# A change to a kernel

A Trainium2 kernel in Tile. Each change is traced through the code before it is run; then its result is given, and at the end why.

## The inputs

From the reference program:

~~~python
D_MODEL = 2048
BATCH = 1
SEQ = 256
DEPTH = 2
GRID_W = 64
POOL_WINDOWS = (2, 4, 8, 16)
POOL_GROUPS = 4
POOL_GROUP_W = D_MODEL // 16
POOL_W = POOL_GROUPS * POOL_GROUP_W
ATT_HEAD_DIM = 128
ATT_HEADS = (D_MODEL - POOL_W) // ATT_HEAD_DIM
ATT_KV_HEADS = 4
ATT_GROUP = ATT_HEADS // ATT_KV_HEADS
Q_W = ATT_HEADS * ATT_HEAD_DIM
KV_W = ATT_KV_HEADS * ATT_HEAD_DIM
Q_BLOCK = 128
ROPE_THETA = 10000.0
AB_IN_W = POOL_W + Q_W + 2 * KV_W
AB_OUT_W = POOL_W + Q_W
MLSTM_HEADS = 8
MLSTM_HEAD_DIM = D_MODEL // MLSTM_HEADS
MLSTM_W = MLSTM_HEADS * MLSTM_HEAD_DIM
MLSTM_CHUNK = 64
C_IN_W = 4 * MLSTM_W + 4 * MLSTM_HEADS
FORGET_BIAS = 3.0
D_FF = 5632
CONV_WIDTH = 3
NORM_EPS = 1e-6
kernel_name = "hybrid_pool_gqa_mlstm_convffn_encoder"
_drawn_inputs = setup_inputs
def setup_inputs(seed: int = 0) -> dict:
    key = jax.random.key(seed)
    ks = jax.random.split(key, 20)
    n_even = (DEPTH + 1) // 2
    n_odd = DEPTH // 2
    f32 = jnp.float32
    def dense(k, shape, fan_in):
        return jax.random.normal(k, shape, f32) * (fan_in ** -0.5)
    def gain(k, shape):
        return 1.0 + 0.02 * jax.random.normal(k, shape, f32)
    x = jax.random.normal(ks[0], (BATCH, SEQ, D_MODEL), f32)
    norm_mix = gain(ks[1], (DEPTH, D_MODEL))
    norm_ffn = gain(ks[2], (DEPTH, D_MODEL))
    w_in_ab = dense(ks[3], (n_even, D_MODEL, AB_IN_W), D_MODEL)
    pool_w = dense(ks[4], (n_even, POOL_GROUPS, POOL_GROUP_W, POOL_GROUP_W), POOL_GROUP_W)
    pool_scale = gain(ks[5], (n_even, POOL_W))
    q_norm = gain(ks[6], (n_even, ATT_HEAD_DIM))
    k_norm = gain(ks[7], (n_even, ATT_HEAD_DIM))
    w_out_ab = dense(ks[8], (n_even, AB_OUT_W, D_MODEL), AB_OUT_W)
    w_in_c = dense(ks[9], (n_odd, D_MODEL, C_IN_W), D_MODEL)
    gate_base = jnp.array([0.0, FORGET_BIAS, 0.0, FORGET_BIAS], f32)[None, :, None]
    b_gate_c = (gate_base + 0.1 * jax.random.normal(ks[10], (n_odd, 4, MLSTM_HEADS), f32)).reshape(
        n_odd, 4 * MLSTM_HEADS
    )
    h_norm_c = gain(ks[11], (n_odd, MLSTM_W))
    w_out_c = dense(ks[12], (n_odd, MLSTM_W, D_MODEL), MLSTM_W)
    w_up = dense(ks[13], (DEPTH, D_MODEL, 2 * D_FF), D_MODEL)
    conv_w = dense(ks[14], (DEPTH, CONV_WIDTH, 2 * D_FF), CONV_WIDTH)
    conv_b = 0.02 * jax.random.normal(ks[15], (DEPTH, 2 * D_FF), f32)
    w_down = dense(ks[16], (DEPTH, D_FF, D_MODEL), D_FF)
    return {
        "x": x,
        "norm_mix": norm_mix,
        "norm_ffn": norm_ffn,
        "w_in_ab": w_in_ab,
        "pool_w": pool_w,
        "pool_scale": pool_scale,
        "q_norm": q_norm,
        "k_norm": k_norm,
        "w_out_ab": w_out_ab,
        "w_in_c": w_in_c,
        "b_gate_c": b_gate_c,
        "h_norm_c": h_norm_c,
        "w_out_c": w_out_c,
        "w_up": w_up,
        "conv_w": conv_w,
        "conv_b": conv_b,
        "w_down": w_down,
    }
def setup_inputs(seed=0):
    import zlib
    import numpy as np
    out = dict(_drawn_inputs(seed))
    spreads = {}
    factors = {'pool_scale': 4.151,
     'q_norm': 8.0,
     'k_norm': 8.0,
     'h_norm_c': 23.05,
     'norm_ffn': 3.138,
     'conv_b': 3.208}
    for name, (base, spread) in spreads.items():
        noise = np.random.default_rng([zlib.crc32(name.encode()), seed]).standard_normal(out[name].shape)
        drawn = base * np.exp(spread * noise) if base else spread * noise
        out[name] = jnp.asarray(drawn.astype(out[name].dtype))
    for name, factor in factors.items():
        out[name] = (out[name] * factor).astype(out[name].dtype)
    return out
~~~

## The kernel

This version passes the check below.

~~~python
from contextlib import ExitStack
import numpy as np
import concourse.bass as bass
import concourse.tile as tile
from concourse import mybir
from concourse._compat import with_exitstack
F32 = mybir.dt.float32
F32R = mybir.dt.float32r
AF = mybir.ActivationFunctionType
ALU = mybir.AluOpType
AX = mybir.AxisListType
PSUM = bass.MemoryType.PSUM
P = 128
D = 2048
S = 256
KT = D // P
GRID_W = 64
THETA = 10000.0
EPS = 1e-6
HD = 128
HEADS = 12
KVH = 4
GROUP = HEADS // KVH
WINDOWS = (2, 4, 8, 16)
MH = 8
MD = 256
DFF = 5632
FT = DFF // P
FCH = [8, 8, 8, 8, 8, 4]
CH = 8
NEG = -1.0e30
ATT_PARTS = [[4 + h for h in range(8)], [0, 1, 2, 3], [4 + h for h in range(8, 12)]]
ML_PARTS = [list(range(12)), list(range(12, 16))]
C_GAIN = 0
C_ID = 64
C_ONE = C_ID + P
C_CONV = C_ONE + P
C_PSC = C_CONV + 2 * 88 * 4
C_HN = C_PSC + 4
NC_ALL = C_HN + 16
A_QN = 0
A_COS = A_QN + 512
A_PW = A_COS + 512
A_INV = A_PW + 512
NC_ATT = A_INV + 1024
M_MSK = 0
M_BG = M_MSK + 512
NC_ML = M_BG + 32
class Stream:
    def __init__(self, nc, wpool, spool, srcs, load_ahead, split_ahead):
        self.nc, self.wpool, self.spool, self.srcs = nc, wpool, spool, srcs
        self.la, self.sa = load_ahead, split_ahead
        self.w, self.hl = {}, {}
        self.n_load = self.n_split = self.at = 0
    def _load(self):
        i = self.n_load
        w = self.wpool.tile([P, CH * P], F32, tag="w", name=f"w{i}")
        self.nc.sync.dma_start(w, self.srcs[i])
        self.w[i] = w
        self.n_load += 1
    def _split(self):
        i = self.n_split
        w = self.w.pop(i)
        hl = self.spool.tile([P, 2, CH * P], F32R, tag="hl", name=f"hl{i}")
        self.nc.scalar.copy(hl[:, 0, :], w)
        self.nc.vector.tensor_sub(hl[:, 1, :], w, hl[:, 0, :].bitcast(F32))
        self.hl[i] = hl
        self.n_split += 1
    def ahead(self, i):
        n = len(self.srcs)
        while self.n_load < min(n, i + self.la + 1):
            if self.n_load >= self.n_split + self.la - self.sa + 1:
                self._split()
            self._load()
        while self.n_split < min(n, i + self.sa + 1):
            self._split()
    def next(self):
        i = self.at
        self.ahead(i)
        self.at += 1
        return self.hl.pop(i)
class Weave:
    def __init__(self):
        self.t, self.q = 0.0, []
    def add(self, gen, delay=0.0):
        e = [self.t + delay, gen]
        self.q.append(e)
        return e
    def _run(self, e):
        try:
            e[0] = self.t + next(e[1])
        except StopIteration:
            self.q.remove(e)
    def tick(self, dt):
        self.t += dt
        for e in self.q:
            if e[0] <= self.t:
                self._run(e)
                break
    def until(self, done):
        while self.q and not done():
            e = min(self.q, key=lambda e: e[0])
            self.t = max(self.t, e[0])
            self._run(e)
@with_exitstack
def trunk(ctx: ExitStack, tc: tile.TileContext, xT, call, catt, cml, wgate, weights, out):
    nc = tc.nc
    v, a, g, pe = nc.vector, nc.scalar, nc.gpsimd, nc.tensor
    def pool(name, bufs, **kw):
        return ctx.enter_context(tc.tile_pool(name=name, bufs=bufs, **kw))
    cp = pool("const", 1)
    xp = pool("xres", 1)
    actp = pool("act", 1)
    wp = pool("wraw", 6)
    sp = pool("wsplit", 4)
    smp = pool("small", 2)
    sm1 = pool("small1", 1)
    mmp = pool("mm", 2, space=PSUM)
    psp = pool("ps", 4, space=PSUM)
    cst = cp.tile([P, NC_ALL], F32, tag="call", name="cst")
    a.dma_start(cst[:, :C_CONV], call[:, :C_CONV])
    x = xp.tile([P, KT, S], F32, tag="x", name="x")
    st = Stream(nc, wp, sp, weights, 5, 2)
    for i in range(4):
        nc.sync.dma_start(x[:, 4 * i : 4 * i + 4, :], xT[:, 4 * i : 4 * i + 4, :])
        st.n_load < 3 and st._load()
    a.dma_start(cst[:, C_CONV:], call[:, C_CONV:])
    wv = Weave()
    ident = cst[:, C_ID : C_ID + P]
    ones = cst[:, C_ONE : C_ONE + P]
    def gain(n, k):
        c = C_GAIN + n * KT + k
        return cst[:, c : c + 1]
    def mm(out_, lhsT, rhs, start, stop):
        pe.matmul(out_, lhsT, rhs, start=start, stop=stop, skip_group_check=True)
    def rsqrt(ss, n, scale, name):
        t = smp.tile([P, n], F32, tag=f"rv{n}", name=f"rv_{name}")
        v.tensor_scalar(t, ss, scale, EPS, ALU.mult, ALU.add)
        y = smp.tile([P, n], F32, tag=f"ry{n}", name=f"ry_{name}")
        g.tensor_tensor(y, t, mhalf[:, :n], ALU.pow)
        e = smp.tile([P, n], F32, tag=f"re{n}", name=f"re_{name}")
        v.tensor_mul(e, y, y)
        v.tensor_mul(e, e, t)
        v.tensor_scalar(e, e, -0.5, 1.5, ALU.mult, ALU.add)
        v.tensor_mul(e, e, y)
        return e
    mhalf = cp.tile([P, 8], F32, tag="mhalf", name="mhalf")
    v.memset(mhalf, -0.5)
    class Norm:
        def __init__(self, n):
            self.n = n
            self.xx = actp.tile([P, KT, 2, S], F32R, tag="A", name=f"xx{n}")
            self.acc = sm1.tile([P, S], F32, tag="acc", name=f"acc{n}")
            self.done = 0
        def add(self, k, cnt):
            n = self.n
            for j in range(k, k + cnt):
                a.activation(self.xx[:, j, 0, :], x[:, j, :], AF.Copy, scale=gain(n, j))
                v.scalar_tensor_tensor(
                    self.xx[:, j, 1, :], x[:, j, :], gain(n, j),
                    self.xx[:, j, 0, :].bitcast(F32), ALU.mult, ALU.subtract)
                if self.done == 0:
                    a.activation(self.acc, x[:, j, :], AF.Square)
                else:
                    sq = smp.tile([P, S], F32, tag="sq", name=f"sq{n}_{j}")
                    a.activation(sq, x[:, j, :], AF.Square)
                    g.tensor_add(self.acc, self.acc, sq)
                self.done += 1
        def finish(self):
            n = self.n
            pt = psp.tile([P, 512], F32, tag="ps", name=f"nps{n}")
            for t in range(2):
                mm(pt[:, t : t + 1], self.acc[:, t * P : t * P + P], ones[:, 0:1], True, True)
            self.rcol = rsqrt(pt[:, 0:2], 2, 1.0 / D, f"n{n}")
            yield 2.5
            dg = smp.tile([P, 2, P], F32, tag="sq", name=f"dg{n}")
            for t in range(2):
                v.tensor_scalar_mul(dg[:, t, :], ident, self.rcol[:, t : t + 1])
            yield 1.0
            pr = psp.tile([P, 512], F32, tag="ps", name=f"npr{n}")
            mm(pr[:, 0:S], ones, dg.rearrange("p a b -> p (a b)"), True, True)
            self.R = sm1.tile([P, S], F32, tag="R", name=f"R{n}")
            v.tensor_copy(self.R, pr[:, 0:S])
        def finish_now(self):
            for _ in self.finish():
                pass
    def stat_group(act, kts, name):
        ps = mmp.tile([P, 2, 2, S], F32, tag="mm", name=name)
        stat_part(ps, act, kts, True, True)
        return ps
    def stat_part(ps, act, kts, first, last):
        n = len(kts)
        hl = None
        for i, k in enumerate(kts):
            if i % 4 == 0:
                hl = st.next()
            src = act(k)
            for m in range(2):
                c = ((i % 4) * 2 + m) * P
                mm(ps[:, m].rearrange("p a b -> p (a b)"), hl[:, 0, c : c + P],
                   src.rearrange("p a b -> p (a b)"), first and i == 0, False)
                mm(ps[:, m, 1, :], hl[:, 1, c : c + P], src[:, 0, :], False, last and i == n - 1)
            wv.tick(0.645)
    def mov_group(act, name):
        ps = mmp.tile([P, 2, 512], F32, tag="mm", name=name)
        hl = None
        for k in range(KT):
            if k % 2 == 0:
                hl = st.next()
            src = act(k)
            c = (k % 2) * 512
            for t in range(2):
                xh, xl = src[:, 0, t * P : t * P + P], src[:, 1, t * P : t * P + P]
                mm(ps[:, t, :], xh, hl[:, 0, c : c + 512], k == 0, False)
                mm(ps[:, t, :], xh, hl[:, 1, c : c + 512], False, False)
                mm(ps[:, t, :], xl, hl[:, 0, c : c + 512], False, k == KT - 1)
            wv.tick(1.29)
        return ps
    def gather(tp, ps, name):
        tb = tp.tile([P, 2, S], F32, tag="tb", name=f"tb_{name}")
        a.copy(tb, ps[:, :, 1, :])
        v.tensor_add(tb, ps[:, :, 0, :], tb)
        return tb
    def bc(ap, n):
        return ap.unsqueeze(1).to_broadcast([ap.shape[0], n, ap.shape[1]])
    def out_proj(cat, norm, tp, name, parts, ready):
        pss = [mmp.tile([P, 2, 2, S], F32, tag="mm", name=f"op{name}_{i}") for i in range(2)]
        for i, kts in enumerate(parts):
            ready(i)
            for ps in pss:
                stat_part(ps, cat, kts, i == 0, i == len(parts) - 1)
        for d2 in range(KT // 2):
            ps = pss[d2] if d2 < 2 else stat_group(cat, sum(parts, []), f"op{name}_{d2}")
            u = gather(tp, ps, f"op{name}_{d2}")
            xs = x[:, 2 * d2 : 2 * d2 + 2, :]
            g.tensor_add(xs, xs, u)
            norm.add(2 * d2, 2)
    def attention_layer(norm, nxt):
        with ExitStack() as es:
            def lp(name, bufs):
                return es.enter_context(tc.tile_pool(name=name, bufs=bufs, reuse_waits="tile"))
            kp, tp, t1p = lp("att_c", 1), lp("att_t", 2), lp("att_1", 1)
            kc = tp.tile([P, A_PW], F32, tag="rot", name="katt")
            a.dma_start(kc, catt[:, :A_PW])
            catb = [actp.tile([P, 8, 2, S], F32R, tag=f"B{i}", name=f"cat{i}") for i in range(2)]
            def cat(k):
                return catb[k // 8][:, k % 8]
            tab = kp.tile([P, 4, 2, P], F32, tag="tab", name="tab")
            for i in range(4):
                gn = kc[:, A_QN + i * P : A_QN + (i + 1) * P]
                tr = kc[:, A_COS + (i % 2) * 2 * P : A_COS + (i % 2 + 1) * 2 * P]
                g.tensor_mul(tab[:, i], tr.rearrange("p (t d) -> p t d", t=2), bc(gn, 2))
            def block(ps, ti, dst, name):
                rot = tp.tile([P, 2, 512], F32, tag="rot", name=f"rot_{name}")
                q0s, t2s = [], []
                for t in range(2):
                    q0 = tp.tile([P, 512], F32, tag="q0", name=f"q0_{name}{t}")
                    a.activation(q0, ps[:, t, :], AF.Copy, scale=norm.rcol[:, t : t + 1])
                    g.tensor_mul(rot[:, t, :].rearrange("p (h d) -> p h d", h=4),
                                 q0.rearrange("p (h d) -> p h d", h=4), bc(tab[:, ti, t], 4))
                    t2 = t1p.tile([P, 512], F32, tag=f"qt2{t}", name=f"qt2_{name}{t}")
                    q4 = q0.rearrange("p (h a b c) -> p h a b c", h=4, a=2, b=2)
                    o4 = t2.rearrange("p (h a b c) -> p h a b c", h=4, a=2, b=2)
                    gs = tab[:, ti + 1, t].rearrange("p (a b c) -> p a b c", a=2, b=2)
                    for b in range(2):
                        gb = gs[:, :, b, :].unsqueeze(1).to_broadcast([P, 4, 2, 32])
                        v.tensor_mul(o4[:, :, :, b, :], q4[:, :, :, 1 - b, :], gb)
                    q0s.append(q0)
                    t2s.append(t2)
                for t in range(2):
                    (g, v)[t].tensor_add(rot[:, t, :], rot[:, t, :], t2s[t])
                for t in range(2):
                    g.tensor_mul(q0s[t], q0s[t], q0s[t])
                yield 4.0
                ss = smp.tile([P, 8], F32, tag="qss", name=f"qss_{name}")
                def scales():
                    for t in range(2):
                        v.tensor_reduce(ss[:, 4 * t : 4 * t + 4], q0s[t].rearrange("p (h d) -> p h d", h=4),
                                        AX.X, ALU.add)
                    return rsqrt(ss, 8, 1.0 / HD, f"q{name}")
                rq = None
                if name == "k":
                    rq = scales()
                    yield 4.0
                    for t in range(2):
                        r4 = rot[:, t, :].rearrange("p (h d) -> p h d", h=4)
                        v.tensor_mul(r4, r4, rq[:, 4 * t : 4 * t + 4].unsqueeze(2).to_broadcast([P, 4, P]))
                    yield 2.5
                for h2 in range(2):
                    tr = psp.tile([P, 2, S], F32, tag="ps", name=f"tr_{name}{h2}")
                    for h in range(2):
                        for t in range(2):
                            c = (2 * h2 + h) * P
                            pe.transpose(tr[:, h, t * P : t * P + P], rot[:, t, c : c + P], ident)
                    d = dst(h2)
                    a.copy(d[:, 0], tr)
                    v.tensor_sub(d[:, 1], tr, d[:, 0].bitcast(F32))
                    if rq is None:
                        rq = scales()
                    yield 0.6
                return rq
            def head(h, qt, hh, kt, vt, rq):
                kv = h // GROUP
                sc = psp.tile([P, 2, S], F32, tag="ps", name=f"sc{h}")
                for t in range(2):
                    q_h = qt[:, 0, hh, t * P : t * P + P]
                    q_l = qt[:, 1, hh, t * P : t * P + P]
                    mm(sc[:, t, :], q_h, kt[:, 0, kv, :], t == 0, False)
                    mm(sc[:, t, :], q_h, kt[:, 1, kv, :], False, False)
                    mm(sc[:, t, :], q_l, kt[:, 0, kv, :], False, t == 1)
                mx = smp.tile([P, 2], F32, tag="mx", name=f"mx{h}")
                v.tensor_reduce(mx, sc, AX.X, ALU.max)
                sl = rq[:, :, h % 4]
                v.scalar_tensor_tensor(mx, mx, -1.0, sl, ALU.mult, ALU.mult)
                pr = tp.tile([P, 2, S], F32, tag="pr", name=f"pr{h}")
                sm = smp.tile([P, 2], F32, tag="sm", name=f"sm{h}")
                for t in range(2):
                    a.activation(pr[:, t, :], sc[:, t, :], AF.Exp, bias=mx[:, t : t + 1], scale=sl[:, t : t + 1],
                                 accum_out=sm[:, t : t + 1])
                v.reciprocal(sm, sm)
                for t in range(2):
                    a.activation(pr[:, t, :], pr[:, t, :], AF.Copy, scale=sm[:, t : t + 1])
                yield 5.0
                tr = psp.tile([P, 2, S], F32, tag="ps", name=f"ptr{h}")
                for s_ in range(2):
                    for t in range(2):
                        pe.transpose(tr[:, s_, t * P : t * P + P], pr[:, t, s_ * P : s_ * P + P], ident)
                pt = tp.tile([P, 2, 2, S], F32R, tag="pt", name=f"pt{h}")
                a.copy(pt[:, 0], tr)
                v.tensor_sub(pt[:, 1], tr, pt[:, 0].bitcast(F32))
                yield 3.5
                while "v" not in done:
                    yield 1.0
                ov = psp.tile([P, 2, S], F32, tag="ps", name=f"ov{h}")
                for s_ in range(2):
                    v_h = vt[:, 0, s_, kv * P : kv * P + P]
                    v_l = vt[:, 1, s_, kv * P : kv * P + P]
                    mm(ov[:, 0, :], v_h, pt[:, 0, s_, :], s_ == 0, False)
                    mm(ov[:, 0, :], v_h, pt[:, 1, s_, :], False, False)
                    mm(ov[:, 0, :], v_l, pt[:, 0, s_, :], False, s_ == 1)
                c = cat(4 + h)
                a.copy(c[:, 0, :], ov[:, 0, :])
                v.tensor_sub(c[:, 1, :], ov[:, 0, :], c[:, 0, :].bitcast(F32))
                done.add(h)
            def xx(k):
                return norm.xx[:, k]
            done = set()
            kt = kp.tile([P, 2, 4, S], F32R, tag="kt", name="kt")
            vt = kp.tile([P, 2, 2, 512], F32R, tag="vt", name="vt")
            def k_block(ps):
                fin = norm.finish()
                yield next(fin)
                yield from block(ps, 2, lambda h2: kt[:, :, 2 * h2 : 2 * h2 + 2, :], "k")
                yield from fin
            def q_block(ps, qb, gap):
                qt = [tp.tile([P, 2, 2, S], F32R, tag="qt", name=f"qt{qb}{i}") for i in range(2)]
                rq = yield from block(ps, 0, lambda h2: qt[h2], f"q{qb}")
                rs = smp.tile([P, 8], F32, tag="rs", name=f"rs{qb}")
                v.tensor_scalar_mul(rs, rq, HD ** -0.5)
                rs = rs.rearrange("p (t h) -> p t h", t=2)
                for hh in range(4):
                    wv.add(head(qb * 4 + hh, qt[hh // 2], hh % 2, kt, vt, rs), 1.0 + gap * hh)
            def pool_group(ps, g2):
                if g2 == 0:
                    pw = tp.tile([P, 4, P], F32, tag="rot", name="pw")
                    a.dma_start(pw.rearrange("p g d -> p (g d)"), catt[:, A_PW : A_PW + 512])
                    inv = tp.tile([P, 4, S], F32, tag="rot", name="inv")
                    a.dma_start(inv.rearrange("p g d -> p (g d)"), catt[:, A_INV:])
                    pool_c.extend((pw, inv))
                pw, inv = pool_c
                u = gather(tp, ps, f"pool{g2}")
                v.tensor_mul(u, u, bc(norm.R, 2))
                yield 0.6
                mss = []
                for j in range(2):
                    gi = 2 * g2 + j
                    w = WINDOWS[gi]
                    eng = (v, g)[gi == 2]
                    pad = tp.tile([P, S + 16], F32, tag="q0", name=f"pad{gi}")
                    g.memset(pad, 0.0)
                    g.tensor_copy(pad[:, 8 : 8 + S], u[:, j, :])
                    n, ln = 1, S + 16
                    cur = pad
                    while n < w:
                        nx = t1p.tile([P, S + 16], F32, tag=("w", f"qt2{j}")[n.bit_length() % 2],
                                      name=f"w{gi}_{n}")
                        ln -= n
                        eng.tensor_add(nx[:, :ln], cur[:, :ln], cur[:, n : n + ln])
                        cur, n = nx, 2 * n
                    o = 8 - w // 2
                    ms = tp.tile([P, S], F32, tag="pr", name=f"ms{gi}")
                    eng.tensor_mul(ms, cur[:, o : o + S], inv[:, gi])
                    eng.tensor_sub(ms, ms, u[:, j, :])
                    mss.append(ms)
                    yield 1.0
                yield 3.0
                py = psp.tile([P, 2, S], F32, tag="ps", name=f"py{g2}")
                for j in range(2):
                    gi = 2 * g2 + j
                    mm(py[:, j, :], pw[:, gi, :], mss[j], True, True)
                    ys = tp.tile([P, S], F32, tag="pr", name=f"ys{gi}")
                    a.activation(ys, py[:, j, :], AF.Copy, scale=cst[:, C_PSC + gi : C_PSC + gi + 1])
                    c = cat(gi)
                    a.copy(c[:, 0, :], ys)
                    v.tensor_sub(c[:, 1, :], ys, c[:, 0, :].bitcast(F32))
                done.add(f"pool{g2}")
            wv.add(k_block(mov_group(xx, "kproj")), 1.0)
            wv.add(q_block(mov_group(xx, "qproj0"), 0, 5.5))
            ps = mov_group(xx, "vproj")
            vf = tp.tile([P, 2, 512], F32, tag="rot", name="vf")
            for t in range(2):
                a.activation(vf[:, t, :], ps[:, t, :], AF.Copy, scale=norm.rcol[:, t : t + 1])
            a.copy(vt[:, 0], vf)
            v.tensor_sub(vt[:, 1], vf, vt[:, 0].bitcast(F32))
            done.add("v")
            for qb in (1, 2):
                wv.add(q_block(mov_group(xx, f"qproj{qb}"), qb, (5.5, 4.5)[qb - 1]))
            pool_c = []
            for g2 in range(2):
                wv.add(pool_group(stat_group(xx, list(range(KT)), f"pool{g2}"), g2))
            need = [set(range(8)), {"pool0", "pool1"}, set(range(8, 12))]
            def ready(i):
                wv.until(lambda: need[i] <= done)
            out_proj(cat, nxt, tp, "0", ATT_PARTS, ready)
    def mlstm_layer(norm, nxt):
        with ExitStack() as es:
            def lp(name, bufs):
                return es.enter_context(tc.tile_pool(name=name, bufs=bufs, reuse_waits="tile"))
            kp, tp, t1p = lp("ml_c", 1), lp("ml_t", 2), lp("ml_1", 1)
            kc = kp.tile([P, NC_ML], F32, tag="kc", name="kml")
            a.dma_start(kc, cml)
            wgf = t1p.tile([P, KT, 32], F32, tag="vf", name="wgf")
            a.dma_start(wgf, wgate)
            wg = t1p.tile([P, KT, 2, 32], F32R, tag="at", name="wg")
            a.copy(wg[:, :, 0, :], wgf)
            v.tensor_sub(wg[:, :, 1, :], wgf, wg[:, :, 0, :].bitcast(F32))
            identr = kp.tile([P, P], F32R, tag="identr", name="identr")
            a.copy(identr, ident)
            catb = [actp.tile([P, 8, 2, S], F32R, tag=f"B{i}", name=f"mcat{i}") for i in range(2)]
            def cat(k):
                return catb[k // 8][:, k % 8]
            def xx(k):
                return norm.xx[:, k]
            def gates():
                ps = psp.tile([P, 2, 2, 32], F32, tag="ps", name="gps")
                for k in range(KT):
                    src = norm.xx[:, k]
                    for t in range(2):
                        xh, xl = src[:, 0, t * P : t * P + P], src[:, 1, t * P : t * P + P]
                        first = k == 0 and t == 0
                        mm(ps[:, t].rearrange("p a b -> p (a b)"), xh,
                           wg[:, k].rearrange("p a b -> p (a b)"), first, False)
                        mm(ps[:, t, 1, :], xl, wg[:, k, 0, :], False, k == KT - 1)
                gb = kp.tile([P, 2, 32], F32, tag="gb", name="gb")
                a.copy(gb, ps[:, :, 1, :])
                v.tensor_add(gb, ps[:, :, 0, :], gb)
                gp = kp.tile([P, 2, 2, 40], F32, tag="gp", name="gp")
                v.memset(gp, 0.0)
                bg = kc[:, M_BG : M_BG + 32].rearrange("p (d i h) -> p d i h", d=2, i=2)
                for t in range(2):
                    g4 = gb[:, t, :].rearrange("p (d i h) -> p d i h", d=2, i=2)
                    for i in range(2):
                        for d in range(2):
                            v.scalar_tensor_tensor(
                                gp[:, t, i, d * 32 : d * 32 + 8], g4[:, d, i, :], norm.rcol[:, t : t + 1],
                                bg[:, d, i, :], ALU.mult, ALU.add)
                rows = psp.tile([P, 2, S], F32, tag="ps", name="rows")
                n = 0
                for i in range(2):
                    for t in range(2):
                        mm(rows[0:40, i, t * P : t * P + P], gp[:, t, i, :], ident, n == 0, n == 3)
                        n += 1
                Q = slice(0, 40)
                ra = t1p.tile([40, 4, S], F32, tag="vf", name="rows_a")
                rb = t1p.tile([40, 4, S], F32, tag="at", name="rows_b")
                la, le, ll, B, gg, M, E, on = (r[:, j, :] for r in (ra, rb) for j in range(4))
                f = rows[Q, 1, :]
                a.activation(la, f, AF.Abs)
                a.activation(le, la, AF.Exp, scale=-1.0)
                a.activation(le, le, AF.Ln, bias=1.0)
                v.scalar_tensor_tensor(ll, f, 0.0, le, ALU.min, ALU.subtract)
                v.memset(on, 1.0)
                v.memset(B, 0.0)
                v.memset(M, 0.0)
                v.tensor_tensor_scan(B[0:8], on[0:8], ll[0:8], 0.0, ALU.mult, ALU.add)
                v.tensor_tensor_scan(B[32:40, ::-1], on[32:40], ll[32:40, ::-1], 0.0, ALU.mult, ALU.add)
                v.tensor_sub(gg, rows[Q, 0, :], B)
                v.tensor_tensor_scan(M[0:8], gg[0:8], gg[0:8], 0.0, ALU.max, ALU.max)
                v.tensor_tensor_scan(M[32:40, ::-1], gg[32:40, ::-1], gg[32:40, ::-1], 0.0, ALU.max, ALU.max)
                v.tensor_add(E, B, M)
                a.activation(E, E, AF.Exp, scale=-1.0)
                gr = kp.tile([40, 2, S], F32R, tag="gr", name="gr")
                a.copy(gr[:, 0], gg)
                v.tensor_sub(gr[:, 1], gg, gr[:, 0].bitcast(F32))
                cols = psp.tile([P, 2, 2, 40], F32, tag="ps", name="cols")
                n = 0
                for j, src in enumerate((M, E)):
                    for t in range(2):
                        mm(cols[:, j, t, :], src[:, t * P : t * P + P], ident[0:40, 0:40], n == 0, n == 3)
                        n += 1
                mc = kp.tile([P, 2, 8, 2, 2], F32, tag="mc", name="mc")
                for j in range(2):
                    for t in range(2):
                        for d in range(2):
                            v.tensor_copy(mc[:, j, :, t, d], cols[:, j, t, d * 32 : d * 32 + 8])
                return gr, mc
            def scaled(ps, name, scale, hl):
                u = gather(tp, ps, name)
                v.scalar_tensor_tensor(u, u, scale, bc(norm.R, 2), ALU.mult, ALU.mult)
                if not hl:
                    return u
                r = tp.tile([P, 2, 2, S], F32R, tag=name[0] + "hl", name=f"hl_{name}")
                a.copy(r[:, 0], u)
                v.tensor_sub(r[:, 1], u, r[:, 0].bitcast(F32))
                return r
            blocks = [(0, 0, 0, P, 0), (0, 1, 0, S, P), (1, 0, 0, S, 3 * P), (1, 1, P, P, 5 * P)]
            low = kc[:, M_MSK + P : M_MSK + 2 * P]
            zlow = kc[:, M_MSK : M_MSK + 2 * P]
            upz = kc[:, M_MSK + 2 * P : M_MSK + 4 * P]
            up = kc[:, M_MSK + 2 * P : M_MSK + 3 * P]
            masks = [low, upz, zlow, up]
            def scores(h, q, kk, gr, mc):
                G = psp.tile([P, 2, S], F32, tag="ps", name=f"G{h}")
                for d in range(2):
                    r = d * 32 + h
                    sel = identr[0:40, r : r + 1].to_broadcast([40, P])
                    mm(G[:, d, :], sel, gr[:, 0], d == 0, False)
                    mm(G[:, d, :], sel, gr[:, 1], False, d == 1)
                arg = t1p.tile([P, 6 * P], F32, tag="arg", name=f"arg{h}")
                for (t, d, c, n, o), mk in zip(blocks, masks):
                    v.scalar_tensor_tensor(arg[:, o : o + n], G[:, d, c : c + n], mc[:, 0, h, t, d : d + 1],
                                           mk, ALU.subtract, ALU.min)
                a.activation(arg, arg, AF.Exp)
                qk = psp.tile([P, 2, S], F32, tag="ps", name=f"qk{h}")
                for t in range(2):
                    for e in range(2):
                        q_h, q_l = (q[:, i, e, t * P : t * P + P] for i in range(2))
                        mm(qk[:, t, :], q_h, kk[:, 0, e, :], t == 0 and e == 0, False)
                        mm(qk[:, t, :], q_h, kk[:, 1, e, :], False, False)
                        mm(qk[:, t, :], q_l, kk[:, 0, e, :], False, t == 1 and e == 1)
                den = smp.tile([P, 4], F32, tag="den", name=f"den{h}")
                for i, (t, d, c, n, o) in enumerate(blocks):
                    v.scalar_tensor_tensor(arg[:, o : o + n], qk[:, t, c : c + n], 1.0, arg[:, o : o + n],
                                           ALU.mult, ALU.mult, accum_out=den[:, i : i + 1])
                r = smp.tile([P, 4], F32, tag="denr", name=f"denr{h}")
                v.scalar_tensor_tensor(r, den, -1.0, den, ALU.mult, ALU.max)
                v.tensor_max(r, r, mc[:, 1, h].rearrange("p t d -> p (t d)"))
                v.reciprocal(r, r)
                A = t1p.tile([P, 2, S], F32, tag="Amat", name=f"A{h}")
                v.tensor_scalar_mul(A[:, 0, :], arg[:, P : 3 * P], r[:, 1:2])
                v.scalar_tensor_tensor(A[:, 0, 0:P], arg[:, 0:P], r[:, 0:1], A[:, 0, 0:P], ALU.mult, ALU.add)
                v.tensor_scalar_mul(A[:, 1, :], arg[:, 3 * P : 5 * P], r[:, 2:3])
                v.scalar_tensor_tensor(A[:, 1, P:S], arg[:, 5 * P : 6 * P], r[:, 3:4], A[:, 1, P:S],
                                       ALU.mult, ALU.add)
                tr = psp.tile([P, 2, S], F32, tag="ps", name=f"atr{h}")
                for s_ in range(2):
                    for t in range(2):
                        pe.transpose(tr[:, s_, t * P : t * P + P], A[:, t, s_ * P : s_ * P + P], ident)
                at = t1p.tile([P, 2, 2, S], F32R, tag="at", name=f"at{h}")
                a.copy(at[:, 0], tr)
                v.tensor_sub(at[:, 1], tr, at[:, 0].bitcast(F32))
                return at
            def values(h, at, vt, hh):
                av = psp.tile([P, 2, MD], F32, tag="ps", name=f"av{h}")
                for t in range(2):
                    for s_ in range(2):
                        a_h, a_l = (at[:, i, s_, t * P : t * P + P] for i in range(2))
                        vh, vl = (vt[:, i, s_, hh * MD : hh * MD + MD] for i in range(2))
                        mm(av[:, t, :], a_h, vh, t == 0 and s_ == 0, False)
                        mm(av[:, t, :], a_h, vl, False, False)
                        mm(av[:, t, :], a_l, vh, False, t == 1 and s_ == 1)
                ss = smp.tile([P, 2], F32, tag="hss", name=f"hss{h}")
                hn = t1p.tile([P, 2, MD], F32, tag="hn", name=f"hn{h}")
                for t in range(2):
                    a.activation(hn[:, t, :], av[:, t, :], AF.Square, accum_out=ss[:, t : t + 1])
                r = rsqrt(ss, 2, 1.0 / MD, f"h{h}")
                for t in range(2):
                    a.activation(hn[:, t, :], av[:, t, :], AF.Copy, scale=r[:, t : t + 1])
                return hn
            def gated(h, hn, og):
                tr = psp.tile([P, 2, S], F32, tag="ps", name=f"htr{h}")
                for e in range(2):
                    for t in range(2):
                        pe.transpose(tr[:, e, t * P : t * P + P], hn[:, t, e * P : e * P + P], ident)
                y = t1p.tile([P, 2, S], F32, tag="y", name=f"y{h}")
                for e in range(2):
                    c = C_HN + 2 * h + e
                    v.scalar_tensor_tensor(y[:, e, :], tr[:, e, :], cst[:, c : c + 1], og[:, e, :],
                                           ALU.mult, ALU.mult)
                dst = catb[h // 4][:, (2 * h) % 8 : (2 * h) % 8 + 2]
                a.copy(dst[:, :, 0, :], y)
                v.tensor_sub(dst[:, :, 1, :], y, dst[:, :, 0, :].bitcast(F32))
            gr = mc = None
            for hp in range(MH // 2):
                ps = mov_group(xx, f"mv{hp}")
                if hp == 0:
                    norm.finish_now()
                vf = t1p.tile([P, 2, 512], F32, tag="vf", name=f"mvf{hp}")
                for t in range(2):
                    a.activation(vf[:, t, :], ps[:, t, :], AF.Copy, scale=norm.rcol[:, t : t + 1])
                vt = t1p.tile([P, 2, 2, 512], F32R, tag="vt", name=f"mvt{hp}")
                a.copy(vt[:, 0], vf)
                v.tensor_sub(vt[:, 1], vf, vt[:, 0].bitcast(F32))
                if hp == 0:
                    gr, mc = gates()
                for hh in range(2):
                    h = 2 * hp + hh
                    q = scaled(stat_group(xx, list(range(KT)), f"mq{h}"), f"q{h}", MD ** -0.5, True)
                    kk = scaled(stat_group(xx, list(range(KT)), f"mk{h}"), f"k{h}", 1.0, True)
                    at = scores(h, q, kk, gr, mc)
                    hn = values(h, at, vt, hh)
                    o = scaled(stat_group(xx, list(range(KT)), f"mo{h}"), f"o{h}", 1.0, False)
                    og = t1p.tile([P, 2, S], F32, tag="og", name=f"og{h}")
                    a.activation(og, o, AF.Exp, scale=-1.0)
                    g.tensor_scalar_add(og, og, 1.0)
                    v.reciprocal(og, og)
                    gated(h, hn, og)
            out_proj(cat, nxt, tp, "1", ML_PARTS, lambda i: None)
    def ffn_layer(layer, norm, nxt):
        with ExitStack() as es:
            def lp(name, bufs):
                return es.enter_context(tc.tile_pool(name=name, bufs=bufs, reuse_waits="tile"))
            tp = lp(f"ff{layer}", 2)
            def cw(tl, j):
                c = C_CONV + layer * 88 * 4 + tl * 4 + j
                return cst[:, c : c + 1]
            def xx(k):
                return norm.xx[:, k]
            def up(f, gt, i):
                ps = stat_group(xx, list(range(KT)), f"up{layer}_{f}")
                if f == 0:
                    norm.finish_now()
                u = gather(tp, ps, f"up{layer}_{f}")
                g.tensor_mul(u, u, bc(norm.R, 2))
                y = tp.tile([P, 2, S], F32, tag="y", name=f"y{layer}_{f}")
                for j in range(2):
                    tl = f + j * FT
                    a.activation(y[:, j, :], u[:, j, :], AF.Identity, scale=cw(tl, 1), bias=cw(tl, 3))
                    v.scalar_tensor_tensor(y[:, j, 1:S], u[:, j, 0 : S - 1], cw(tl, 0), y[:, j, 1:S],
                                           ALU.mult, ALU.add)
                    v.scalar_tensor_tensor(y[:, j, 0 : S - 1], u[:, j, 1:S], cw(tl, 2), y[:, j, 0 : S - 1],
                                           ALU.mult, ALU.add)
                s_ = tp.tile([P, S], F32, tag="silu", name=f"s{layer}_{f}")
                a.activation(s_, y[:, 0, :], AF.Silu)
                v.tensor_mul(s_, s_, y[:, 1, :])
                a.copy(gt[:, i, 0, :], s_)
                v.tensor_sub(gt[:, i, 1, :], s_, gt[:, i, 0, :].bitcast(F32))
            def down_evac(u, d0, last):
                xs = x[:, d0 : d0 + 2, :]
                if last and nxt is None:
                    v.tensor_add(xs, xs, u)
                    nc.sync.dma_start(out[:, d0 : d0 + 2, :], xs)
                    return
                g.tensor_add(xs, xs, u)
                if last:
                    nxt.add(d0, 2)
            def down(c, gt, last):
                for d2 in range(KT // 2):
                    ps = stat_group(lambda k: gt[:, k], list(range(FCH[c])), f"dn{layer}_{c}_{d2}")
                    down_evac(gather(tp, ps, f"dn{layer}_{c}_{d2}"), 2 * d2, last)
            f, gts = 0, []
            for c, n in enumerate(FCH):
                gt = actp.tile([P, 8, 2, S], F32R, tag=f"B{c % 2}", name=f"g{layer}_{c}")
                gts.append(gt)
                for i in range(n):
                    up(f, gt, i)
                    f += 1
                if c:
                    down(c - 1, gts[c - 1], False)
            down(len(FCH) - 1, gts[-1], True)
    norms = [Norm(0)]
    norms[0].add(0, KT)
    norms.append(Norm(1))
    attention_layer(norms[0], norms[1])
    norms.append(Norm(2))
    ffn_layer(0, norms[1], norms[2])
    norms.append(Norm(3))
    mlstm_layer(norms[2], norms[3])
    ffn_layer(1, norms[3], None)
def _stat(w, kts):
    k = len(kts)
    t = w.reshape(k, P, 2, P)[:, :, :, :]
    return t.reshape(k // 4, 4, P, 2, P).transpose(0, 2, 1, 3, 4).reshape(k // 4, P, CH * P)
def _mov(w):
    return w.reshape(KT // 2, 2, P, 512).transpose(0, 2, 1, 3).reshape(KT // 2, P, CH * P)
def _out_chunks(w, parts):
    t = w.reshape(KT, P, D)
    def some(kts, c):
        return _stat(t[kts][:, :, c : c + 256].reshape(len(kts) * P, 256), kts)
    out = [some(kts, c) for kts in parts for c in (0, 256)]
    return np.concatenate(out + [some(sum(parts, []), c) for c in range(512, D, 256)])
def _att_chunks(w_in, w_out):
    pool_w, q_w = 512, HEADS * HD
    cols = [pool_w + q_w, pool_w, pool_w + q_w + 512, pool_w + 512, pool_w + 1024]
    a = [_mov(w_in[:, c : c + 512]) for c in cols]
    a += [_stat(w_in[:, c : c + 256], range(KT)) for c in (0, 256)]
    return np.concatenate(a), _out_chunks(w_out, ATT_PARTS)
def _ml_chunks(w_in, w_out):
    a = []
    for hp in range(MH // 2):
        a.append(_mov(w_in[:, 2 * D + hp * 512 : 2 * D + hp * 512 + 512]))
        for h in (2 * hp, 2 * hp + 1):
            for part in (0, 1, 3):
                c = part * D + h * MD
                a.append(_stat(w_in[:, c : c + 256], range(KT)))
    return np.concatenate(a), _out_chunks(w_out, ML_PARTS)
def _up_chunks(w):
    t = w.reshape(KT // 4, 4, P, 2, FT, P)
    return np.ascontiguousarray(t.transpose(4, 0, 2, 1, 3, 5)).reshape(FT * (KT // 4), P, CH * P)
def _down_chunks(w):
    out, k0 = [], 0
    for n in FCH:
        rows = w[k0 * P : (k0 + n) * P]
        out += [_stat(rows[:, c : c + 256], range(n)) for c in range(0, D, 256)]
        k0 += n
    return np.concatenate(out)
def _ffn_order():
    seq, u, d = [], 0, 0
    for c, n in enumerate(FCH):
        seq += [("u", u + i) for i in range(4 * n)]
        u += 4 * n
        if c:
            m = FCH[c - 1] // 4 * 8
            seq += [("d", d + i) for i in range(m)]
            d += m
    m = FCH[-1] // 4 * 8
    seq += [("d", d + i) for i in range(m)]
    return seq
def _constants():
    rows = S // GRID_W
    row = np.repeat(np.arange(rows), GRID_W).astype(np.float32)
    col = np.tile(np.arange(GRID_W), rows).astype(np.float32)
    half = HD // 2
    inv = (1.0 / (np.float32(THETA) ** (np.arange(0, half, 2, dtype=np.float32) / np.float32(half)))).astype(np.float32)
    ar, ac = row[:, None] * inv[None, :], col[:, None] * inv[None, :]
    ang = np.concatenate([ar, ar, ac, ac], axis=-1).astype(np.float32)
    cos, sin = np.cos(ang), np.sin(ang)
    sign = np.tile(np.repeat(np.array([-1.0, 1.0], np.float32), 32), 2)
    sin = sin * sign[None, :]
    cs = np.stack([cos.reshape(2, P, HD), sin.reshape(2, P, HD)])
    cs = cs.transpose(2, 0, 1, 3).reshape(P, 512).astype(np.float32)
    t = np.arange(S)
    cnt = np.stack([np.clip(t + w // 2, 0, S) - np.clip(t - w // 2, 0, S) for w in WINDOWS])
    invc = np.broadcast_to((np.float32(1.0) / cnt.astype(np.float32)).reshape(1, -1), (P, 4 * S))
    i = np.arange(P)
    low = np.where(i[None, :] <= i[:, None], 0.0, NEG).astype(np.float32)
    up = np.where(i[None, :] >= i[:, None], 0.0, NEG).astype(np.float32)
    z = np.zeros((P, P), np.float32)
    masks = np.concatenate([z, low, up, z], axis=1)
    return cs, invc, masks
def kernel(**inputs):
    import concourse.bacc as _bacc
    from concourse.bass_utils import run_bass_kernel_spmd as _run
    f32 = np.float32
    i = {k: np.ascontiguousarray(val) for k, val in inputs.items()}
    cs, invc, masks = _constants()
    def per_part(vec):
        return vec.reshape(-1, P).T
    gains = np.concatenate(
        [per_part(i[n][l]) for l in range(2) for n in ("norm_mix", "norm_ffn")], axis=1)
    conv = []
    for l in range(2):
        parts = [per_part(i["conv_w"][l, j]) for j in range(3)] + [per_part(i["conv_b"][l])]
        conv.append(np.stack(parts, axis=2).reshape(P, 88 * 4))
    call = np.concatenate(
        [gains, np.eye(P, dtype=f32), np.ones((P, P), f32)] + conv
        + [per_part(i["pool_scale"][0]), per_part(i["h_norm_c"][0])], axis=1)
    assert call.shape[1] == NC_ALL
    def rolled(vec):
        return vec.reshape(2, 2, 32)[:, ::-1].reshape(HD)
    def rep(vec):
        return np.broadcast_to(vec.reshape(1, -1), (P, vec.size))
    qn, kn = i["q_norm"][0], i["k_norm"][0]
    catt = np.concatenate(
        [rep(qn), rep(rolled(qn)), rep(kn), rep(rolled(kn)), cs,
         i["pool_w"][0].transpose(1, 0, 2).reshape(P, 512), invc], axis=1)
    assert catt.shape[1] == NC_ATT
    cml = np.concatenate([masks, rep(i["b_gate_c"][0])], axis=1)
    wgate = i["w_in_c"][0][:, 4 * D :].reshape(KT, P, 32).transpose(1, 0, 2)
    a_in, a_out = _att_chunks(i["w_in_ab"][0], i["w_out_ab"][0])
    m_in, m_out = _ml_chunks(i["w_in_c"][0], i["w_out_c"][0])
    arrays = {
        "xT": i["x"][0].T.reshape(KT, P, S).transpose(1, 0, 2),
        "call": call, "catt": catt, "cml": cml, "wgate": wgate,
        "a_in": a_in, "a_out": a_out, "m_in": m_in, "m_out": m_out,
    }
    for l in range(2):
        arrays[f"up{l}"] = _up_chunks(i["w_up"][l])
        arrays[f"dn{l}"] = _down_chunks(i["w_down"][l])
    arrays = {k: np.ascontiguousarray(val) for k, val in arrays.items()}
    nc = _bacc.Bacc("TRN2", target_bir_lowering=False, num_devices=1)
    t = {k: nc.dram_tensor(f"in_{k}", val.shape, F32, kind="ExternalInput").ap() for k, val in arrays.items()}
    o = nc.dram_tensor("out", (P, KT, S), F32, kind="ExternalOutput").ap()
    def chunks(name):
        return [t[name][j] for j in range(arrays[name].shape[0])]
    def ffn(l):
        u, d = chunks(f"up{l}"), chunks(f"dn{l}")
        return [(u if w == "u" else d)[j] for w, j in _ffn_order()]
    weights = chunks("a_in") + chunks("a_out") + ffn(0) + chunks("m_in") + chunks("m_out") + ffn(1)
    with tile.TileContext(nc, schedule_with_timeline_sim=True) as tc:
        trunk(tc, t["xT"], t["call"], t["catt"], t["cml"], t["wgate"], weights, o)
    r = _run(nc, [{f"in_{k}": val for k, val in arrays.items()}], core_ids=[0])
    y = r.results[0]["out"]
    return np.ascontiguousarray(y.transpose(1, 0, 2).reshape(D, S).T).reshape(1, S, D)
~~~

## The check

Each version is built for the chip and then run in the instruction-level simulator with its race detector on. The run must end, and the outputs must be finite and agree with the reference within bounds. A version can fail by a data race, a semaphore race, a deadlock, NaN or inf, wrong values, a read of memory that it has not written, or a refusal by the build. The simulator fills memory that was never written with NaN and refuses most reads of bytes that still belong to an earlier tile. Tile gives a tile its slot at its first write; tiles of one tag take their slots in the order in which the code first writes them, while other ready work may be reordered; a deadlock over slots is found when the kernel is built.

## Change 1, to the kernel above

~~~diff
--- before.py
+++ after.py
@@ -271,7 +271,7 @@
                     (g, v)[t].tensor_add(rot[:, t, :], rot[:, t, :], t2s[t])
                 for t in range(2):
                     g.tensor_mul(q0s[t], q0s[t], q0s[t])
-                yield 4.0
+                yield 2.5
                 ss = smp.tile([P, 8], F32, tag="qss", name=f"qss_{name}")
                 def scales():
                     for t in range(2):
@@ -320,7 +320,7 @@
                 v.reciprocal(sm, sm)
                 for t in range(2):
                     a.activation(pr[:, t, :], pr[:, t, :], AF.Copy, scale=sm[:, t : t + 1])
-                yield 5.0
+                yield 3.5
                 tr = psp.tile([P, 2, S], F32, tag="ps", name=f"ptr{h}")
                 for s_ in range(2):
                     for t in range(2):
@@ -328,7 +328,7 @@
                 pt = tp.tile([P, 2, 2, S], F32R, tag="pt", name=f"pt{h}")
                 a.copy(pt[:, 0], tr)
                 v.tensor_sub(pt[:, 1], tr, pt[:, 0].bitcast(F32))
-                yield 3.5
+                yield 2.5
                 while "v" not in done:
                     yield 1.0
                 ov = psp.tile([P, 2, S], F32, tag="ps", name=f"ov{h}")
@@ -414,7 +414,7 @@
             v.tensor_sub(vt[:, 1], vf, vt[:, 0].bitcast(F32))
             done.add("v")
             for qb in (1, 2):
-                wv.add(q_block(mov_group(xx, f"qproj{qb}"), qb, (5.5, 4.5)[qb - 1]))
+                wv.add(q_block(mov_group(xx, f"qproj{qb}"), qb, (4.5, 3.0)[qb - 1]))
             pool_c = []
             for g2 in range(2):
                 wv.add(pool_group(stat_group(xx, list(range(KT)), f"pool{g2}"), g2))
~~~

### Trace

1. The hunks, in order.
 - `block`: the yield before `ss` goes from 4.0 to 2.5. This moves the emission of the `qss`, `tr_*`, `kt` and `qt` writes.
 - `head`: the yield before `ptr{h}` goes from 5.0 to 3.5 (tags `pr`, `ps`, `pt`).
 - `head`: the yield before `ov{h}` goes from 3.5 to 2.5 (`ps`, `cat`).
 - The gaps between heads go to 4.5 for block 1 and 3.0 for block 2.
 No operand, shape or address changes. Only the order of emission between generators moves.

2. Weave rule: `tick` runs at most one entry, the first in list order with `e[0] <= self.t`. `mov_group` ticks 16 times by 1.29 and `stat_part` ticks 0.645 per k. Take t = 0 at the end of kproj.
 - k block runs at 1.29, 3.87, 6.45, 11.61, 14.19, 15.48, 16.77 and 18.06.
 - `rcol` is written at 1.29, before `block` reads it. `R` is written at 18.06, long before the pool reads it.

3. Block 0 runs at 21.93, 24.51, 25.80 and 27.09. Heads 0–3 are due at 28.09, 33.59, 39.09 and 44.59.
 - h0 scores at 28.38, transposes at 32.25, then polls `while "v" not in done` every tick until 41.28. Its ov follows at 42.57.
 - h1, h2 and h3 then score at 43.86, 45.15 and 46.44, with ptr1 only at 47.73.
 Does a third `pr` with 2 slots jam? pr3 waits for ptr1. ptr1 needs pr1 and a `ps` slot, and its order in `ps` follows sc3, whose matmuls need only qt and kt. sc1 and sc2 are freed by their exps, so there is no cycle.

4. Do the qt slots (2) hold? Block 1 writes qt at 65.79 and 67.08, after head 3's scores. Block 2 writes at 87.72 and 88.365. Heads 4–7 score at 69.66, 74.82, 79.98 and 83.205, all earlier, so old qt readers precede new writers. `rs` and `re8` likewise have only two live.

5. Pool part, list order h8, h9, h10, h11, p0. Heads 8–11 are added at 89.01, due 90.01, 93.01, 96.01 and 99.01. p0 is added at 92.88. Emission:
 - 90.30 sc8/pr8; 93.525 sc9/pr9; 94.17 ptr8; 94.815 p0 gather.
 - 95.46 p0: ms0 (tag `pr`), due again 96.46.
 - 96.105 sc10/pr10; 96.75 ov8; 97.395 ptr9.
 - 98.04 p0: ms1 (tag `pr`), due 99.04.
 - 99.33 h11 (due 99.01, ahead of p0): sc11/pr11, due 102.83.
 - 99.975 ov9; 100.62 ptr10; 101.265 p0 reaches `yield 3.0`, due 104.265; 103.20 ov10.
 - In `out_proj` part 0, where `ready(0)` is already met: 103.845 ptr11; 104.49 p0: py0, ys0, ys1.

6. Does the `pr` tag, `bufs` 2, survive that order? Its first writes are pr8, pr9, ms0, pr10, ms1, pr11, ys0, ys1.
 - ms0 takes pr8's slot after ptr8, and pr10 takes pr9's after ptr9.
 - ms1 takes pr10's slot after ptr10. sc11 sits before ptr10 in `ps` but needs no `pr` slot; it occupies one of four banks.
 - pr11 then needs ms0 or ms1 released. Their last reader is `mm(py[:, j, :], pw[:, gi, :], mss[j], True, True)`.

7. Can py0 be written before pr11 exists? py0 is tag `ps`, as is ptr11, and the code writes ptr11 first (103.845 against 104.49). First writes within a tag keep code order, so py0's first matmul follows ptr11's first transpose. That transpose reads `pr[:, t, ...]` of head 11. The ring is: pr11 waits for ms0's slot, ms0 for py0's matmul, py0 for ptr11's turn in `ps`, ptr11 for pr11. Reordering other ready work does not open it, since every link is a slot, a tag order or a data dependency.

8. Is the same ring present before the change? With the old delays ms0 is at 94.815, ms1 at 96.105, pr9 at 96.75, ptr8 at 98.685, py0 at 100.62, and ptr9 is due only at 101.75. There py0 precedes ptr9 in `ps`, so ms0 is freed for pr9. The shorter gap 3.0 and wait 3.5 let head 11 slip between ms1 and py0, and its transpose ahead of py0.

9. Remaining places: pw and inv follow the rot_q1 and rot_q2 transposes; pt has at most two live. Operands and sizes are unchanged.

10. Weighing: the slot ring of step 7 holds on every schedule and would be met while the kernel is being built. No race or value fault is found ahead of it. The forecast is a deadlock over the `pr` and `ps` slots.

Verdict before the run: it deadlocks (chance of passing: 6 in 100).

### Result

The version deadlocked.

~~~text
DeadlockException: Deadlock detected!
Tile pr11_1630 (needed by I-1632, InstActivation from kernel.py::318) is waiting for a slot of tag 'pr' of pool 'att_t' (bufs=2); all of that tag's slots are held by ms0_1539, ms1_1604.
Tile hl56_1891 (needed by I-1892, InstTensorCopy from kernel.py::65) is waiting for a slot of tag 'hl' of pool 'wsplit' (bufs=4); all of that tag's slots are held by hl52_1796, hl53_1817, hl54_1849, hl55_1870.
Tile w62_1979 (needed by I-1980, InstDMACopy from kernel.py::58) is waiting for a slot of tag 'w' of pool 'wraw' (bufs=6); all of that tag's slots are held by w56_1815, w57_1847, w58_1868, w59_1889, w60_1910, w61_1958.
If the tiles on a line above must be live at the same time, raise bufs= for their tag or give some of them another tag.
  line 800, in kernel: with tile.TileContext(nc, schedule_with_timeline_sim=True) as tc:
~~~

## Trying a fix

Steps 6 and 7 of the trace found this fault: pr11_1630 is denied a `pr` slot (bufs=2) by ms0_1539 and ms1_1604, and the hl56 and w62 lines are weight tiles queued behind it. A repair must hold ms0 and ms1 outside the slots that the heads need; `q0` is idle there.

~~~diff
--- before.py
+++ after.py
@@ -389,5 +389,5 @@
                         cur, n = nx, 2 * n
                     o = 8 - w // 2
-                    ms = tp.tile([P, S], F32, tag="pr", name=f"ms{gi}")
+                    ms = tp.tile([P, S], F32, tag="q0", name=f"ms{gi}")
                     eng.tensor_mul(ms, cur[:, o : o + S], inv[:, gi])
                     eng.tensor_sub(ms, ms, u[:, j, :])
~~~

`pr` then passes between heads, and pr11 waits only for ptr9, emitted earlier. `q0` runs pad0, ms0, pad1, ms1: each pad is freed by its first window add, so ms1 takes pad1's slot. pad2 waits for py0, which needs no later `q0` tile. The slot size stays 2048 bytes, so no space is added. ys0 and ys1 follow ptr10 and ptr11. The remaining risk is a later ring hidden by this one. Chance of passing: 90 in 100.

The patched version passed the check.

The run confirms that taking ms0 and ms1 out of `pr` cures the fault for the check; the patched version was not run on a chip. The change's delays and gaps are all kept. "`q0` is idle there" is false: the heads use no `q0`, but `pad` is allocated with `tag="q0"`. What is given up is overlap: pad2 now waits for py0's first matmul. "A repair must hold ms0 and ms1 outside the slots that the heads need" is too strict: the version before the change keeps them in `pr` and, with its old delays, passes the check.

## Why change 1 failed

The rule comes from the check above: first writes of one tag keep code order, and a tile waits until a slot of its tag is released. A wait for a slot therefore cannot end when the release of every holder needs a write queued, in another tag, behind a reader of the waiting tile. The old delays protected these lines by emitting py0 (100.62) before ptr9 was due (101.75).

On a chip. The build stops while the instructions are being ordered, so no program exists and nothing reaches a chip.

The trace in hindsight. Steps 5 to 7 decided it, and both runs agree with them: the failing version deadlocked, and the patched version, which moves only the tag of `ms` and leaves every delay of the change alone, passed. So the ring needs both the new order of emission and the shared `pr` slots, and the shorter delays pass the check once the `ms` tiles are out of `pr`. The deadlock also bears out step 7's reading that reordering other ready work does not open the ring.

To carry over. When a change can move the order in which interleaved generators that share tags emit their writes, list the new first-write order for each shared tag. Then check that, whenever a tile waits for a slot, some holder can be released without waiting, through slots, first-write order or data, for that tile itself.
